# A change to a kernel

A Trainium2 kernel in raw Bass. Each change is traced through the code before it is run; then its result is given, and at the end why.

## The inputs

From the reference program:

~~~python
D_MODEL = 1024
BATCH = 1
SEQ = 512
DEPTH = 1
HEAD_DIM = 64
D_MIX = D_MODEL
A_HEADS = D_MIX // 2 // HEAD_DIM
A_KV = A_HEADS // 4
B_HEADS = D_MIX // 2 // HEAD_DIM
B_KV = B_HEADS // 4
D_A = A_HEADS * HEAD_DIM
D_B = B_HEADS * HEAD_DIM
KV_A = A_KV * HEAD_DIM
KV_B = B_KV * HEAD_DIM
N_HEADS_TOTAL = A_HEADS + B_HEADS
SWA_WINDOW = 128
ATTN_BLOCK = 128
CMP_LEN = 32
CMP_STRIDE = 16
CMP_HIDDEN = 256
SEL_LEN = 64
SEL_TOPK = 16
NSA_WINDOW = 512
NSA_Q_CHUNK = 32
N_NSA_BRANCHES = 3
N_BUCKETS = 32
MAX_DISTANCE = 128
FORCE_BONUS = 1e4
EPS = 1e-6
PROJ_SIZES = (D_A, KV_A, KV_A, D_A,
              D_B, KV_B, KV_B, KV_B, KV_B, KV_B, KV_B, D_B, B_HEADS * N_NSA_BRANCHES)
D_PROJ = sum(PROJ_SIZES)
CONV_WIDTH = D_MODEL
CONV_K = 3
RET_HEADS = 4
RET_QK_DIM = D_MODEL // RET_HEADS
RET_V_DIM = 2 * RET_QK_DIM
RET_QK = RET_HEADS * RET_QK_DIM
RET_V = RET_HEADS * RET_V_DIM
CHUNK = 128
ROPE_BASE = 10000.0
D_FF = -(-8 * D_MODEL // (3 * 256)) * 256
def setup_inputs(seed=0):
    out = dict(first_inputs(seed))
    for name, value in second_inputs(seed + 1).items():
        if name != "x":
            out[name + "_2"] = value
    return out
def setup_inputs(seed=0):
    import zlib
    import numpy as np
    out = dict(_drawn_inputs(seed))
    spreads = {}
    factors = {'b_ada': 8.0,
     'norm_gain': 3.95,
     'b_nsa_gate': 8.0,
     'q_gain_a': 8.0,
     'k_gain_a': 8.0,
     'sinks': 32.564,
     'q_gain_b': 8.0,
     'k_gain_cmp': 8.0,
     'k_gain_sel': 8.0,
     'k_gain_win': 8.0,
     'cmp_pos_k': 8.0,
     'w_cmp_k1': 3.727,
     'w_cmp_k2': 3.877,
     'rel_bias': 2.795,
     'g_ret_2': 14.527,
     'g_ffn_2': 5.334}
    for name, (base, spread) in spreads.items():
        noise = np.random.default_rng([zlib.crc32(name.encode()), seed]).standard_normal(out[name].shape)
        drawn = base * np.exp(spread * noise) if base else spread * noise
        out[name] = __import__('jax').numpy.asarray(drawn.astype(out[name].dtype))
    for name, factor in factors.items():
        out[name] = (out[name] * factor).astype(out[name].dtype)
    return out
~~~

## The kernel

This version passes the check below. Parts that the changes do not touch are left out, as marked.

~~~python
from contextlib import ExitStack
import numpy as np
import concourse.bass as bass
from concourse import mybir
F32 = mybir.dt.float32
F32R = mybir.dt.float32r
ACT = mybir.ActivationFunctionType
ALU = mybir.AluOpType
AX = mybir.AxisListType.X
P = 128
S = 512
NI = S // P
D = 1024
KT = D // P
SLOTS = 4
AHEAD = 2
HD = 64
EPS = 1e-6
BIG = 1e30
LINE = 384
NC_PAD = 32
CMP_T = 16
RET_HEADS = 4
STRIP = S + (NI - 1) * P
D_FF = 2816
FT = D_FF // P
KC, VC, KS, VS, KW, VW, KA, VA, QA, QB, ZA, ZB = 0, 1, 2, 3, 4, 5, 6, 7, 8, 12, 16, 20
ROW_OUTS = 6
ROW_COL = 1792
IN_COLS = [512, 640]
Q_COLS = [0, 1280]
Z_COLS = [768, 2560]
GB_COL = 3072
GA_COL, GR_COL = 9216, 10240
V_C, V_ADA, V_NORM, V_CONV, V_RET, V_MIX, V_FFN, V_FIN, V_GAIN = 0, 8, 32, 40, 64, 80, 88, 96, 104
N_VEC = 110
VEC_DMAS, SMALL_DMAS = 3, 26
X_ORDER = (6, 7, 0, 1, 2, 3, 4, 5)
X_ACT = 6
PHASE_OUTS = (16, 9, KT, 3 * KT, 2 * KT, 4 * RET_HEADS, 16 + KT, KT, KT, 2 * FT, KT)
PHASE_UNITS = (KT + 10, 9, KT, 3 * KT, 2 * KT, 8 * RET_HEADS, 16 + KT, 2 * KT, KT, 2 * FT, 3 * KT)
_, U_Z, U_WO, U_CONV, U_YA, U_QKV, U_GATE, U_YR, U_O, U_FF, U_DOWN = (
    sum(PHASE_UNITS[:n]) for n in range(len(PHASE_UNITS)))
_, O_Z, O_WO, O_CONV, O_YA, O_QKV, O_GATE, O_YR, O_O, O_FF, O_DOWN = (
    sum(PHASE_OUTS[:n]) for n in range(len(PHASE_OUTS)))
N_OUTS = sum(PHASE_OUTS)
U_KA, U_Q = KT, KT + 2
U_OF = U_Z - ZA
NORM_TILES = [QA, QA + 1, QA + 2, QA + 3, QB, QB + 1, QB + 2, QB + 3, KA, KS, KW]
NORM_GAINS = [0, 0, 0, 0, 1, 1, 1, 1, 2, 4, 5]
NORM_GROUPS = [(0, 4), (4, 8), (8, 11)]
STATS_IN = {(16, 1): (0, 1), (17, 0): (2,), (17, 1): (3,), (17, 2): (4, 5), (18, 0): (6,), (18, 1): (7,), (18, 2): (8,),
            (19, 0): (9,), (19, 1): (10,)}
HMS_AT = {17: 0, 18: 1, 19: 2}
CS_BANK = (4, 1)
CONVERT_AT = 61
GB_AT = 7
VAL_AT = 4
U_LAST = U_Z + 8
BCAST_AT = {18: (0, 1), 19: (2, 3), 20: (4, 5), 21: (6, 7), 22: (8,), 23: (9, 10)}
NORM_O = [O_WO, O_O, O_DOWN]
FIN_ORDER = (1, 2, 3, 0)
MIX_TILES = ((0,), (1, 2), (3, 4), (5,), (6,), (7,), (), ())
FFN_TILES = ((0, 1), (2, 3, 4), (5, 6, 7), ())
RS_BANK = [(O_QKV + j) % 4 for j in range(4)]
N_GROUPS = 3 * NI
N_ATT = 8 * N_GROUPS
STEPS = N_ATT + 9
TAIL_LAST = N_ATT + 5
class Step:
    def __init__(self, s):
        self.group, n = divmod(s, 8)
        self.i, self.branch = divmod(self.group, 3)
        self.j, self.g = divmod(n, 2)
        self.head = 4 * self.g + self.j
        blocks = self.i + 1 if self.branch else min(2, self.i + 1)
        self.width = P * blocks
        self.first_block = self.i + 1 - blocks
def norm_group(t):
    return [a <= t < b for a, b in NORM_GROUPS].index(True)
def att(s):
    return Step(s)
def tails_at(s):
    return [(i, half) for i in range(NI) for half in range(2)
            if s == (24 * i + 29 + half if i < NI - 1 else 24 * i + 13 + 16 * half)]
class Own:
    def __init__(self, eng, sem):
        self.eng, self.sem, self.base, self.n, self.it, self.per = eng, sem, 0, 0, None, 0
    def __call__(self, ins):
        ins.then_inc(self.sem, 1)
        self.n += 1
        return ins
    def wait(self):
        v = self.base + self.n
        self.eng.wait_ge(self.sem, v if self.it is None else self.it * self.per + v)
    def begin(self, it, per, first=0):
        self.base += self.n
        self.n, self.it, self.per = 0, it, per
        self.base -= first * per
        self.first = first
    def end(self, count):
        assert self.n == self.per, (self.n, self.per)
        self.base += self.first * self.per + count * self.per
        self.n, self.it = 0, None
def at(it, per, base):
    return base if it is None else it * per + base
def hybrid_block(nc, x, c, w_ada, b_ada, norm_gain, w_in, b_nsa_gate, q_gain_a, k_gain_a, sinks,
# ... lines 108 to 111 left out
    line_dram = nc.dram_tensor("bias_line", [16, 16, LINE], F32).ap()
    x1_dram = nc.dram_tensor("x1_spill", [P, KT, S], F32).ap()
    with ExitStack() as stack:
        KB = 1024
        BASE = 16512
        def sb(name, shape, kb, dt=F32):
            return nc.alloc_sbuf_tensor_at(name, shape, dt, offset=BASE + int(kb * KB))
        def sem(name):
            return stack.enter_context(nc.semaphore(name))
# ... lines 121 to 124 left out
        def const(name, shape, dt=F32):
            t = sb(name, shape, c_at[0] / KB, dt)
            c_at[0] += (int(np.prod(shape[1:])) * 4 + 31) // 32 * 32
            return t
# ... lines 129 to 132 left out
        ones1 = const("ones1", [P, 1])
        half_sel = const("half_select", [P, 2])
        minus_half = const("minus_half", [P, 1])
        csilu = const("csilu", [P, 8])
# ... lines 137 to 166 left out
        coef = const("coefficient", [P, 2, 8])
        assert c_at[0] <= 56 * KB, c_at
        cos_t = sb("cos", [P, S], 56)
        sin_t = sb("sin", [P, S], 58)
        R = 60
        x_t = sb("x_t", [P, KT, S], R + 131)
        x_tok = sb("x_tok", [P, NI, D], R)
        x_r = sb("x_rstd", [P, KT, S], R)
        t_h = sb("t_h", [P, 2, S], R + 95)
        ada = sb("w_ada_shift_scale", [P, 4, KT, 2, P], R + 16)
        ada_g = sb("w_ada_gate", [P, 2, 2, D], R + 112)
        acc = sb("ada_sum", [P, 2, 2, 2, P], R + 99)
        acc_g = sb("ada_sum_gate", [P, D], R + 44)
        line = sb("bias_lines", [P, LINE], 58)
        rel_wide = sb("rel_bias_wide", [97, 8, 16], R + 89)
        rs_row = sb("rstd_row", [P, S], R + 128)
        vec = sb("vec", [P, P], R + 93)
        vec2 = sb("vec2", [2 * CMP_T, P], R + 94)
        sqx = sb("sqx", [P, D], R + 83)
        onehot = sb("onehot", [97, LINE], R + 87)
        band_a = sb("band_a", [P, 8, 256], R)
        band_b = sb("band_b", [P, 8, S], R + 8)
        w1 = sb("w_cmp1", [P, CMP_T, 256], R + 24)
        shifted = sb("shifted", [P, 2, S], R + 40)
        xp = sb("cmp_in", [P, CMP_T, 2, NC_PAD], R + 44)
# ... lines 192 to 261 left out
        ps = nc.alloc_psum_tensor("ps", [P, 8, S], F32)
# ... lines 263 to 278 left out
        ada_in = [sem(f"ada_in{k}") for k in range(4)]
        nrm = {n: sem(n) for n in ("x_done xh_done xl_done xsq_done ss_done nst_mm ms_done rs_done nbc_mm rb_done t_done h_done l_done").split()}
        k_group0 = (ka0[:], proj[:, KC], proj[:, VC])
        def gate_of(branch):
            return gates[:].rearrange("p i (h b) -> p i h b", b=3)[:, :, :, branch]
        def pe_unit(pe, it, per, u, per_o, o, mov_hi, mov_lo, kts=KT, k0=0, first=True, last=True,
                    hi_sem=None, lo_sem=None, base=0, last_apart=False, hi_at=None,
                    between=None):
# ... lines 287 to 304 left out
        def loads_of(u):
            return u // SLOTS + 1
        def act_convert(act, it, per, u, kts=KT):
            slot = u % SLOTS
            act.wait_ge(raw_in[slot], at(it, 4 * per, 16 * loads_of(u)))
            if u >= SLOTS:
                act.wait_ge(unit_done, at(it, per, u - 3))
            act.activation(whi[:, slot, 0:kts], raw[:, slot, 0:kts], ACT.Copy).then_inc(hi_done, 1)
        def dve_convert(dve, it, per, u, kts=KT):
            slot = u % SLOTS
            dve.wait_ge(hi_done, at(it, per, u + 1))
            nc.vector.tensor_tensor(wlo[:, slot, 0:kts], raw[:, slot, 0:kts], whi[:, slot, 0:kts].bitcast(F32),
                                    ALU.subtract).then_inc(lo_done, 1)
        def heads_of(t, u, kk, order):
            return half_rows(t, u)[:, kk].rearrange(f"p ({order} d) -> p j g d", g=2, j=4)
        def act_convert_q(act, u):
            act.wait_ge(raw_in[u % SLOTS], 16 * loads_of(u))
            act.wait_ge(unit_done, u - 3)
            for kk in range(2):
                ins = act.activation(heads_of(whi, u, kk, "j g"), heads_of(raw, u, kk, "g j"), ACT.Copy)
            ins.then_inc(hi_done, 1)
        def dve_convert_q(dve, u):
            dve.wait_ge(hi_done, u + 1)
            for kk in range(2):
                ins = nc.vector.tensor_tensor(heads_of(wlo, u, kk, "j g"), heads_of(raw, u, kk, "g j"),
                                              heads_of(whi, u, kk, "j g").bitcast(F32), ALU.subtract)
            ins.then_inc(lo_done, 1)
        def convert_at(conv, conv_q, eng, u):
            if U_Q <= u < U_Z:
                conv_q(eng, u)
            else:
                conv(eng, None, 0, u, ROW_OUTS if u < KT else KT)
        def act_out(act, it, per, u, dst, o, func, scale=1.0):
            count = at(it, per, u + 1)
            apart(act, it)
            act.wait_ge(unit_done, count)
            act.activation(dst, ps[:, o % 4], func, scale=scale).then_inc(evac, 1)
        def apart(eng, it):
            if it is not None:
                eng.wait_ge(hi_done, 1)
        def half_rows(t, u):
            return t[:, u % SLOTS].rearrange("p k n -> p (k n)").rearrange("p (a n) -> p a n", a=2)
        def tile_of(t, it, per, n):
            if it is None:
                return t[:, n]
            return t[:, bass.ds(it * per + n, 1)].rearrange("p a n -> p (a n)")
        def act_at(t):
            return (t - 4) % FT
        def col_of(t, it, per, n):
            return t[:, n:n + 1] if it is None else t[:, bass.ds(it * per + n, 1)]
# ... lines 355 to 366 left out
        def _(sp):
            for first, src in ((V_C, c), (V_ADA, b_ada), (V_NORM, norm_gain)):
                n = src.shape[1] // P
                sp.dma_start(vec[first:first + n, :], src.rearrange("a (m p) -> (a m) p", p=P)).then_inc(m["vec_in"], 16)
            def load_ada(u):
                for part in range(2):
                    n = part * D + u * P
                    sp.dma_start(ada[:, u % 4, :, part], w_ada_v[:, :, n:n + P]).then_inc(ada_in[u % 4], 16)
            x_v = x[0].rearrange("(i p) d -> p i d", p=P)
            sp.dma_start(x_tok[:, 0:2], x_v[:, 0:2]).then_inc(m["x_in"], 16)
            sp.dma_start(x_tok[:, 2:4], x_v[:, 2:4]).then_inc(m["x_in2"], 16)
            load_ada(0)
            def load(it, per, u, src, kts=KT):
                slot = u % SLOTS
                if u >= SLOTS:
                    converted = at(it, per, u - 3)
                    apart(sp, it)
                    sp.wait_ge(hi_done, converted)
                    sp.wait_ge(lo_done, converted)
                sp.dma_start(raw[:, slot, 0:kts], src).then_inc(raw_in[slot], 16)
            def load_rows(u, src):
                sp.wait_ge(hi_done, u - 3)
                sp.wait_ge(lo_done, u - 3)
                sp.dma_start(half_rows(raw, u), src).then_inc(raw_in[u % SLOTS], 16)
            for u in range(KT):
                if u >= 4:
                    sp.wait_ge(m["ada_done"], u - 3)
                if u:
                    load_ada(u)
                if u >= SLOTS:
                    sp.wait_ge(hi_done, u - 3)
                    sp.wait_ge(lo_done, u - 3)
                block_rows = w_in_v[:, u, ROW_COL:ROW_COL + ROW_OUTS * P].rearrange("p (j n) -> p j n", n=P)
                sp.dma_start(raw[:, u % SLOTS, 0:ROW_OUTS], block_rows).then_inc(raw_in[u % SLOTS], 16)
            for n, a in enumerate(IN_COLS):
                load(None, 0, U_KA + n, w_in_v[:, :, a:a + P])
            for n in range(8):
                a, c2 = Q_COLS[n // 4], n % 4
                load_rows(U_Q + n, w_in_v[:, 2 * c2:2 * c2 + 2, a:a + 512])
                if n % 2 == 0:
                    rows2 = n // 2
                    if rows2 >= 2:
                        sp.wait_ge(m["adag_done"], rows2 - 1)
                    sp.dma_start(ada_g[:, rows2 % 2], w_ada_v[:, n:n + 2, 2048:3072]).then_inc(ada_in[rows2], 16)
            for n in range(9):
                z = min(n, 7)
                a = GB_COL + 24 - P if n == GB_AT else Z_COLS[z // 4] + (z % 4) * P
                load(None, 0, U_Z + n, w_in_v[:, :, a:a + P])
            def wide(n):
                return bass.ds(n, P)
            for k in range(KT):
                load(None, 0, U_WO + k, w_out_v[:, :, k * P:(k + 1) * P])
            for t in range(KT):
                for n, off in enumerate((0, 2048, 1024)):
                    load(None, 0, U_CONV + 3 * t + n, w_in2_v[:, :, off + t * P:off + (t + 1) * P])
            with sp.Fori(0, 4) as it:
                for t in range(2):
                    load(it, 4, U_YA + 2 * t, w_in2_v[:, :, wide(it * 256 + GA_COL + t * P)])
# ... lines 425 to 449 left out
            for n, i in enumerate(FIN_ORDER):
                sp.wait_ge(m["fin_a"], n + 1)
                sp.wait_ge(m["fin_d"], n + 1)
                sp.dma_start(out[0].rearrange("(i p) d -> p i d", p=P)[:, i], out_tok[:, i]).then_inc(m["out_done"], 16)
            sp.wait_ge(m["out_done"], 16 * NI)
        @block.gpsimd
        def _(pool):
# ... lines 457 to 482 left out
            own.wait()
            g.memset(ones1[:], 1.0).then_inc(m["consts"], 1)
            def rsqrt(dst, src, n, parts=P):
                return g.tensor_tensor(dst, src, minus_half[0:parts, :].to_broadcast([parts, n]), ALU.pow)
            pool.wait_ge(m["rms_in"], 1)
            rsqrt(rstd[:], msq[:], NI).then_inc(m["rms_rs"], 1)
            def small(dst, src, name):
                pool.dma_start(dst, src).then_inc(m[name], 16)
            def rows(dst, first, src):
                small(dst[first:first + src.shape[0], :], src, "small_in")
            for head, src in enumerate((q_gain_a, q_gain_b, k_gain_a, k_gain_cmp, k_gain_sel, k_gain_win)):
# ... lines 494 to 510 left out
            pool.dma_start(line_copies, line[:].unsqueeze(1).to_broadcast([P, 2, LINE])).then_inc(m["line_out"], 16)
            pool.wait_ge(m["ada_done"], KT)
            pool.wait_ge(m["hl_done"], KT)
            def load_w1(n, w):
                pool.dma_start(w1[:], w[0].rearrange("(q p) d -> p q d", p=P)).then_inc(m["w1_in"], 16)
# ... lines 516 to 539 left out
            def norm_rs(q):
                pool.wait_ge(nrm["ms_done"], q + 1)
                rsqrt(rstd[:], msq[:], NI).then_inc(nrm["rs_done"], 1)
# ... lines 543 to 548 left out
            g.iota(delta[:], [[1, STRIP]], base=-(NI - 1) * P, channel_multiplier=-1,
                   allow_small_or_imprecise_dtypes=True).then_inc(m["delta_done"], 1)
            pool.wait_ge(m["spill_done"], 16)
            for h in range(RET_HEADS):
# ... lines 553 to 567 left out
        def _(act):
            a = nc.scalar
            act.wait_ge(m["col_done"], 1)
            a.activation(csilu[:], col[:, V_C:V_C + 8], ACT.Silu).then_inc(m["csilu_done"], 1)
            for i in (0, 2):
                act.wait_ge(m["x_in" if i < 2 else "x_in2"], 16)
                if i:
                    act.wait_ge(m["sumsq_done"], 1)
                a.activation(sqx[:], x_tok[:, i], ACT.Square, accum_out=sumsq[:, i:i + 1]).then_inc(m["sumsq_done"], 1)
            for n, k in enumerate(X_ORDER[:X_ACT]):
                act.wait_ge(m["x_tr"], n + 1)
                a.activation(x_t[:, k], ps[:, k], ACT.Copy).then_inc(m["x_ev"], 1)
            def modulation(k):
                act.wait_ge(m["mod_mm"], k + 1)
                sums = ps[:, 6, 448 + 2 * k:450 + 2 * k]
                a.activation(mod[:, k:k + 1], sums[:, 0:1], ACT.Identity,
                             bias=col[:, V_ADA + k:V_ADA + k + 1]).then_inc(m["mod_done"], 1)
                a.activation(s1[:, k:k + 1], sums[:, 1:2], ACT.Identity, bias=mod[:, 8 + k:9 + k],
                             scale=col[:, V_NORM + k:V_NORM + k + 1]).then_inc(m["mod_done"], 1)
            def ada_products(u):
                act.wait_ge(ada_in[u % 4], 32 * (u // 4 + 1))
                act.wait_ge(m["mod_mm"], u - 1)
                for k in range(2):
                    a.activation(acc[:, u % 2, k], ada[:, u % 4, k], ACT.Copy,
                                 scale=csilu[:, k:k + 1]).then_inc(m["ada_first"], 1)
            act.wait_ge(m["rms_bc"], 1)
            a.activation(rs_row[:], ps[:, 7], ACT.Copy).then_inc(m["row_done"], 1)
            act_convert(act, None, 0, 0, ROW_OUTS)
            modulation(0)
            for k in range(KT):
                if k:
                    modulation(k)
                act.wait_ge(m["xr_done"], k + 1)
                act.wait_ge(m["mod_done"], 2 * k + 2)
                shift, scale = mod[:, k:k + 1], s1[:, k:k + 1]
                a.activation(h_hi[:, k], x_r[:, k], ACT.Identity, bias=shift, scale=scale).then_inc(m["hh_done"], 1)
                if k >= 2:
                    act.wait_ge(m["hl_done"], k - 1)
                a.activation(t_h[:, k % 2], x_r[:, k], ACT.Identity, bias=shift, scale=scale).then_inc(m["th_done"], 1)
                if k == 1:
                    act.wait_ge(m["line_mm"], 1)
                    a.activation(line[:], ps[:, 7, 0:LINE], ACT.Copy).then_inc(m["line_ev"], 1)
                if k == 0:
                    act_convert(act, None, 0, 1, ROW_OUTS)
                if k + 2 < KT:
                    ada_products(k + 2)
                act_convert(act, None, 0, k + AHEAD, ROW_OUTS if k + AHEAD < KT else KT)
            for o in range(ROW_OUTS):
                if o < ROW_OUTS - 1:
                    act.wait_ge(m["kv_mm"], o + 1)
                else:
                    act.wait_ge(unit_done, KT)
                a.activation(proj[:, o], ps[:, o], ACT.Copy).then_inc(evac, 1)
            for u in range(U_KA, U_Z):
                convert_at(act_convert, act_convert_q, act, u + AHEAD)
                if u < U_Q:
# ... lines 624 to 629 left out
            def square_head(t):
                if t >= 4:
                    act.wait_ge(m["st_mm"], t - 3)
                else:
                    act.wait_ge(evac, NORM_TILES[t] + 1)
                a.activation(proj[:, 20 + t % 4], proj[:, NORM_TILES[t]], ACT.Square).then_inc(m["sq_done"], 1)
            act.wait_ge(m["adag_done"], 4)
            for n in range(16, 24):
# ... lines 638 to 670 left out
                else:
                    act.wait_ge(m["csub_done"], 1)
                    a.activation(sc[:], sc[:], ACT.Exp, scale=-1.0).then_inc(m["cexp_done"], 1)
                    act_out(act, None, 0, n + U_OF, gb_t[:], n, ACT.Copy)
            act.wait_ge(m["ctr_mm"], 1)
            a.activation(pt[:, 0], ps[:, 2], ACT.Copy).then_inc(m["cpt_a"], 1)
            act.wait_ge(m["gb_add"], 1)
            a.activation(gates[:], gates[:], ACT.Exp, scale=-1.0).then_inc(m["gb_done"], 1)
            for n, t in enumerate((VA, VS, VW)):
                act.wait_ge(m["vt_mm"], n + 1)
# ... lines 681 to 709 left out
            def square(q, k, t, o):
                act.wait_ge(nrm["x_done"], q * KT + k + 1)
                a.activation(t[:, 2 + o % 2], x_t[:, k], ACT.Square).then_inc(nrm["xsq_done"], 1)
            def gain_round(q, k, gain, dst):
                act.wait_ge(nrm["x_done"], q * KT + k + 1)
                a.activation(dst[:, k], x_t[:, k], ACT.Copy, scale=col[:, gain + k:gain + k + 1]).then_inc(nrm["xh_done"], 1)
            def rows_out(q):
                act.wait_ge(nrm["nbc_mm"], q + 1)
                a.activation(rb[:, 0], ps[:, 5], ACT.Copy).then_inc(nrm["rb_done"], 1)
                a.activation(rb[:, 1], ps[:, 5], ACT.Square).then_inc(nrm["rb_done"], 1)
            def round_norm(q, k, dst, t):
                act.wait_ge(nrm["t_done"], q * KT + k + 1)
                a.activation(dst[:, k], t[:, k % 2], ACT.Copy).then_inc(nrm["h_done"], 1)
            for k in range(KT):
                act_convert(act, None, 0, U_WO + k + AHEAD)
# ... lines 725 to 737 left out
            for t in range(KT):
# ... lines 739 to 742 left out
                if t == 1:
                    act.wait_ge(m["lgt_done"], 1)
                    a.activation(lt[:, 1], lt[:, 0], ACT.Exp, scale=-1.0).then_inc(m["lgexp_done"], 1)
            act.wait_ge(m["spill_done"], 16)
            def ret_out(h):
                for t in range(4):
                    act.wait_ge(m["rpv_mm"], 4 * h + t + 1)
                    a.activation(ret[:, 4 * h + t], ps[:, 4 + t], ACT.Copy).then_inc(m["ret_ev"], 1)
            for h in range(RET_HEADS):
                for k in range(8):
# ... lines 753 to 763 left out
                    if k in (3, 5):
                        dst = q_hi if k == 3 else k_hi
                        act.wait_ge(m["rot_done"], 2 * h + (k - 1) // 2)
                        for t in range(2):
                            a.activation(dst[:, t], rot_o[:, t], ACT.Copy).then_inc(m["qkh_done"], 1)
                    if k == 6:
                        for j in range(4):
# ... lines 771 to 836 left out
                    square(2, t, tt, O_DOWN + t)
            act.wait_ge(nrm["rs_done"], 3)
            for n, i in enumerate(FIN_ORDER):
                act.wait_ge(m["fin_mm"], n + 1 if i else 2 * NI)
                a.activation(out_tok[:, i, 0:512], ps[:, 4 + i], ACT.Copy, scale=rstd[:, i:i + 1]).then_inc(m["fin_a"], 1)
        @block.vector
        def _(dve):
            v = nc.vector
            own = Own(dve, m["dve_own"])
            dve.wait_ge(m["col_t"], 1)
            v.tensor_copy(col[:, 0:V_CONV], ps[:, 7, 0:V_CONV]).then_inc(m["col_done"], 1)
            def ada_sum(u, ks):
                if ks[0] == 0:
                    dve.wait_ge(ada_in[u % 4], 32 * (u // 4 + 1))
                for k in ks:
                    dst, src = acc[:, u % 2, k % 2], ada[:, u % 4, k]
                    if k < 2 and u < 2:
                        v.tensor_scalar(dst, src, csilu[:, k:k + 1], None, ALU.mult).then_inc(m["ada_step"], 1)
                    if k < 2:
                        continue
                    if k < 4 and u >= 2:
                        dve.wait_ge(m["ada_first"], 2 * (u - 2) + k - 1)
                    else:
                        dve.wait_ge(m["ada_step"], 8 * u + k - 1 if u < 2 else 6 * u + k + 1)
                    v.scalar_tensor_tensor(out=dst, in0=src, scalar=csilu[:, k:k + 1], in1=dst, op0=ALU.mult,
                                           op1=ALU.add).then_inc(m["ada_step"], 1)
                if ks[-1] == KT - 1:
                    dve.wait_ge(m["ada_step"], 8 * u + 8 if u < 2 else 6 * u + 10)
                    v.tensor_tensor(acc[:, u % 2, 0], acc[:, u % 2, 0], acc[:, u % 2, 1], ALU.add).then_inc(m["ada_done"], 1)
            dve.wait_ge(m["csilu_done"], 1)
            own(v.scalar_tensor_tensor(out=mod[:, 8:16], in0=col[:, V_ADA + 8:V_ADA + 16], scalar=1.0,
                                       in1=col[:, V_NORM:V_NORM + 8], op0=ALU.add, op1=ALU.mult))
            for i in (1, 3):
                dve.wait_ge(m["x_in" if i < 2 else "x_in2"], 16)
                own.wait()
                own(v.tensor_tensor_reduce(t_h[:].rearrange("p a n -> p (a n)"), x_tok[:, i], x_tok[:, i], 1.0, 0.0, ALU.mult,
                                           ALU.add, sumsq[:, i:i + 1]))
            own.wait()
            dve.wait_ge(m["sumsq_done"], 2)
            v.tensor_scalar(msq[:], sumsq[:], 1.0 / D, EPS, ALU.mult, ALU.add).then_inc(m["rms_in"], 1)
            for n, k in enumerate(X_ORDER[X_ACT:]):
                dve.wait_ge(m["x_tr"], X_ACT + n + 1)
                v.tensor_copy(x_t[:, k], ps[:, k]).then_inc(m["x_ev2"], 1)
            ada_sum(0, range(KT))
            def x_rstd(k):
                dve.wait_ge(m["row_done"], 1)
                at_k = X_ORDER.index(k)
                if at_k < X_ACT:
                    dve.wait_ge(m["x_ev"], at_k + 1)
                else:
                    dve.wait_ge(m["x_ev2"], at_k - X_ACT + 1)
                v.tensor_tensor(x_r[:, k], x_t[:, k], rs_row[:], ALU.mult).then_inc(m["xr_done"], 1)
            x_rstd(0)
            dve_convert(dve, None, 0, 0, ROW_OUTS)
            ada_sum(1, range(KT))
            dve_convert(dve, None, 0, 1, ROW_OUTS)
            for u in range(KT):
                if u and u < KT - 1:
                    ada_sum(u + 1, range(KT))
                dve.wait_ge(m["th_done"], u + 1)
                v.tensor_tensor(h_lo[:, u], t_h[:, u % 2], h_hi[:, u].bitcast(F32), ALU.subtract).then_inc(m["hl_done"], 1)
                if u < KT - 1:
                    x_rstd(u + 1)
                dve_convert(dve, None, 0, u + 2, ROW_OUTS if u + 2 < KT else KT)
            dve.wait_ge(m["small_in"], 16 * SMALL_DMAS)
            own(v.tensor_scalar(nsink[:], nsink[:], -1.0, None, ALU.mult))
            for u in range(U_KA, U_Z):
                convert_at(dve_convert, dve_convert_q, dve, u + AHEAD)
                if u == U_KA:
                    dve.wait_ge(m["col_t"], 2)
                    own(v.tensor_copy(col[:, V_CONV:N_VEC], ps[:, 7, V_CONV:N_VEC]))
# ... lines 908 to 912 left out
                if c is not None:
                    dve.wait_ge(ada_in[c], 64 + 16)
                    for k in (2 * c, 2 * c + 1):
                        src = ada_g[:, c % 2, k % 2]
                        if k == 0:
                            own(v.tensor_scalar(acc_g[:], src, csilu[:, 0:1], None, ALU.mult))
                            continue
                        own.wait()
                        if k and k % 2 == 0:
                            dve.wait_ge(m["adag_done"], c)
                        ins = v.scalar_tensor_tensor(out=acc_g[:], in0=src, scalar=csilu[:, k:k + 1],
                                                     in1=acc_g[:], op0=ALU.mult, op1=ALU.add)
                        if k % 2 == 0:
# ... lines 926 to 1038 left out
            def compressed_branch(i):
                dve.wait_ge(m["co_mm"], i + 1)
                v.tensor_tensor(ob[:, i].rearrange("p (h d) -> p h d", h=8),
                                ps[:, 4 + i].rearrange("p (h d) -> p h d", h=8),
                                ccoef[:, i].unsqueeze(2).to_broadcast([P, 8, HD]), ALU.mult).then_inc(m["co_done"], 1)
            for s in range(STEPS):
                if s < N_ATT:
                    u = att(s)
                    G = s // 8
# ... lines 1048 to 1131 left out
            def norm_ms(q):
                dve.wait_ge(nrm["nst_mm"], q + 1)
                v.tensor_scalar(msq[:], ps[:, 4, 0:NI], 1.0 / D, EPS, ALU.mult, ALU.add).then_inc(nrm["ms_done"], 1)
            def norm_tile(q, k, gain, t):
                if k == 0:
                    dve.wait_ge(nrm["rb_done"], 2 * q + 2)
                if k >= 2:
                    dve.wait_ge(nrm["l_done"], q * KT + k - 1)
                v.scalar_tensor_tensor(out=t[:, k % 2], in0=x_t[:, k], scalar=col[:, gain + k:gain + k + 1], in1=rb[:, 0],
                                       op0=ALU.mult, op1=ALU.mult).then_inc(nrm["t_done"], 1)
            def norm_rest(q, k, t, lo, hi):
                dve.wait_ge(nrm["h_done"], q * KT + k + 1)
                v.tensor_tensor(lo[:, k], t[:, k % 2], hi[:, k].bitcast(F32), ALU.subtract).then_inc(nrm["l_done"], 1)
# ... lines 1145 to 1227 left out
                def rotate(x):
                    for n, (x0, x1, op) in enumerate(((cos_t, sin_t, ALU.subtract), (sin_t, cos_t, ALU.add))):
                        if n:
                            own.wait()
                        own(v.tensor_tensor(rot_t[:, 0], x[:, 0], x0[:], ALU.mult))
                        own(v.tensor_tensor(rot_t[:, 1], x[:, 1], x1[:], ALU.mult))
                        own.wait()
                        ins = v.tensor_tensor(rot_o[:, n], rot_t[:, 0], rot_t[:, 1], op)
                        if n == 0:
                            own(ins)
                        else:
                            ins.then_inc(m["rot_done"], 1)
                def rest(hi, lo, base):
                    for t in range(2):
                        dve.wait_ge(m["qkh_done"], 4 * h + base + t + 1)
                        v.tensor_tensor(lo[:, t], rot_o[:, t], hi[:, t].bitcast(F32), ALU.subtract).then_inc(m["qkl_done"], 1)
                def p_mult(j):
                    if j >= 2:
                        dve.wait_ge(m["pl_done"], 4 * h + j - 1)
                    dve.wait_ge(m["rs_mm"], 4 * h + j + 1)
                    cut = (NI - 1 - j) * P
                    v.scalar_tensor_tensor(out=p_f[:, j % 2], in0=ps[:, RS_BANK[j]], scalar=0.0625,
                                           in1=strip[:, cut:cut + S], op0=ALU.mult, op1=ALU.mult).then_inc(m["pm_done"], 1)
                def p_rest(j):
                    dve.wait_ge(m["ph_done"], 4 * h + j + 1)
                    v.tensor_tensor(p_lo[:, j], p_f[:, j % 2], p_hi[:, j].bitcast(F32), ALU.subtract).then_inc(m["pl_done"], 1)
# ... lines 1254 to 1283 left out
                        def v_rest(j):
                            dve.wait_ge(m["vh_done"], 4 * h + j + 1)
                            v.scalar_tensor_tensor(out=v_lo[:, j], in0=ps[:, 4 + j], scalar=v_mean[:, j:j + 1],
                                                   in1=v_hi[:, j].bitcast(F32), op0=ALU.add,
                                                   op1=ALU.subtract).then_inc(m["vl_done"], 1)
# ... lines 1289 to 1309 left out
                        def ret_rest(t):
                            dve.wait_ge(m["rh_done"], 4 * h + t + 1)
                            v.tensor_tensor(ret_lo[:, 4 * h + t], (val2, val3)[t % 2][:],
                                            ret_hi[:, 4 * h + t].bitcast(F32), ALU.subtract).then_inc(m["rl_done"], 1)
# ... lines 1314 to 1386 left out
        def _(pe):
            def trans(dst, src, parts=P):
                return pe.transpose(dst, src, ident[0:parts, 0:parts])
            def blk(i):
                return slice(i * P, (i + 1) * P)
            def row_on_half(g, bank, cols, src, parts=P):
                wide = src.to_broadcast([parts, HD])
                if g == 0:
                    return trans(ps[0:HD, bank, cols], wide, parts)
                return pe.matmul(ps[HD:P, bank, cols], wide, ident[0:parts, 0:parts], start=True, stop=True)
            pe.wait_ge(m["consts"], 1)
            pe.wait_ge(m["vec_in"], VEC_DMAS * 16)
# ... lines 1399 to 1404 left out
                    if i == NI - 1:
                        mm.then_inc(m["x_tr"], 1)
            def rows_bc(bank):
                for i in range(NI):
                    mm = trans(ps[:, bank, blk(i)], rstd[:, i:i + 1].to_broadcast([P, P]))
                return mm
            def column_sums(bank, src, n, first=0):
                for q in range(n):
                    mm = pe.matmul(ps[:, bank, q:q + 1], src[:, blk(first + q)], ones1[:],
                                   start=True, stop=True)
                return mm
            def mod_sums(u):
                pe.wait_ge(m["ada_done"], u + 1)
                for part in range(2):
                    mm = pe.matmul(ps[:, 6, 448 + 2 * u + part:449 + 2 * u + part], acc[:, u % 2, 0, part], ones1[:],
                                   start=True, stop=True)
                mm.then_inc(m["mod_mm"], 1)
            pe.wait_ge(m["x_ev"], 2)
            pe.wait_ge(m["rms_rs"], 1)
            rows_bc(7).then_inc(m["rms_bc"], 1)
            mod_sums(0)
            for u in range(KT):
                pe.wait_ge(hi_done, u + 1)
                pe.wait_ge(m["hh_done"], u + 1)
                if u == KT - 1:
                    pe.wait_ge(lo_done, u + 1)
                passes = ((whi, h_hi), (wlo, h_hi), (whi, h_lo))
                if u < KT - 1:
                    for n, (w, h) in enumerate(passes):
                        if n == 1:
                            pe.wait_ge(lo_done, u + 1)
# ... lines 1436 to 1438 left out
                        for j in range(ROW_OUTS):
                            if u == 0 and n == 0:
                                at_j = X_ORDER.index(j)
                                if at_j < X_ACT:
                                    pe.wait_ge(m["x_ev"], at_j + 1)
                                else:
                                    pe.wait_ge(m["x_ev2"], at_j - X_ACT + 1)
                            mm = pe.matmul(ps[:, j], w[:, u % SLOTS, j], h[:, u], start=u == 0 and n == 0, stop=False)
                else:
                    for j in range(ROW_OUTS):
# ... lines 1449 to 1458 left out
                if u == 0:
# ... lines 1460 to 1462 left out
                    pe.matmul(ps[:, 7, 0:LINE], rel_wide[:].rearrange("p c h -> p (c h)"), onehot[:], start=True,
                              stop=True).then_inc(m["line_mm"], 1)
            pe.wait_ge(m["line_ev"], 1)
            pe.wait_ge(m["small_in"], SMALL_DMAS * 16)
# ... lines 1467 to 1491 left out
            def head_stats(t):
                pe.wait_ge(m["sq_done"], t + 1)
                for i in range(NI):
                    mm = pe.matmul(ps[:, 4, 8 * t + 2 * i:8 * t + 2 * i + 2], proj[:, 20 + t % 4, blk(i)], half_sel[:],
                                   start=True, stop=True)
                mm.then_inc(m["st_mm"], 1)
            def cmp_hidden(n, c0):
                for c in range(2):
                    for q in range(CMP_T):
                        mm = pe.matmul(ps[:, 7, c0 + 64 * c:c0 + 64 * c + 64], w1[:, q, blk(c)],
                                       xp[:, q].rearrange("p g n -> p (g n)"), start=q == 0, stop=q == CMP_T - 1)
                mm.then_inc(m["c1_mm"], 1)
            def compressed_scores():
                pe.wait_ge(m["qk_done"], 8)
                pe.wait_ge(m["kcmp_done"], 2)
                pe.wait_ge(m["hms_done"], 3)
                pe.wait_ge(evac, O_Z + 6)
                for i in range(NI):
                    for j in range(4):
                        c = (i % 2) * 256 + j * 2 * NC_PAD
                        mm = pe.matmul(ps[:, CS_BANK[i // 2], c:c + 2 * NC_PAD], proj[:, QB + j, blk(i)],
                                       kcz[:].rearrange("p g n -> p (g n)"), start=True, stop=True)
                mm.then_inc(m["cs_mm"], 1)
            def stats_in(n, part):
                for t in STATS_IN.get((n, part), ()):
                    if t in (4, 8):
                        pe.wait_ge(m["hms_done"], t // 4)
                    head_stats(t)
            for n in range(16, 24):
# ... lines 1521 to 1532 left out
                if n == 18:
                    pe.wait_ge(m["kcsq_done"], 1)
                    pe.matmul(ps[0:NC_PAD, 7, 448:450], kc_sq[:], half_sel[:], start=True, stop=True).then_inc(m["kst_mm"], 1)
                if n == 20:
                    pe.wait_ge(m["krs_done"], 1)
# ... lines 1538 to 1561 left out
            def before_attention(part):
                if part == 0:
# ... lines 1564 to 1572 left out
                    return
                pe.wait_ge(m["qk_done"], len(NORM_TILES))
                pe.wait_ge(m["vbd_done"], 8)
                for n, t in enumerate((VA, VS, VW)):
# ... lines 1577 to 1580 left out
            def compressed_out():
                pe.wait_ge(m["cpt_a"], 1)
                pe.wait_ge(m["cpt_d"], 1)
                pe.wait_ge(m["gb_add"], 1)
                pe.wait_ge(m["vt_ev"], 3)
                for i in range(NI):
                    for g in range(2):
                        mm = pe.matmul(ps[:, 4 + i, 256 * g:256 * g + 256], pt[:, g, blk(i)], vbd[:, g], start=True, stop=True)
                    mm.then_inc(m["co_mm"], 1)
            def out_unit(tokens, parts):
                slot = U_WO % SLOTS
                for n in parts:
                    w, y = ((whi, y_hi), (wlo, y_hi), (whi, y_lo))[n]
                    for k in range(KT):
                        mm = pe.matmul(ps[:, O_WO % 4, tokens], w[:, slot, k], y[:, k, tokens],
                                       start=n == 0 and k == 0, stop=n == 2 and k == KT - 1)
                return mm
            def early_out(part):
                if part == 0:
                    pe.wait_ge(hi_done, U_WO + 1)
                    pe.wait_ge(lo_done, U_WO + 1)
                    pe.wait_ge(m["yl_done"], 2 * (NI - 1))
                    out_unit(slice(0, S - P), (0,))
                else:
                    out_unit(slice(0, S - P), (1, 2))
            for s in range(STEPS):
                if s < N_ATT:
# ... lines 1608 to 1614 left out
                    pe.matmul(ps[:, 1 - s % 2, 0:u.width], proj[:, q, blk(u.i)],
                              keys[:, u.first_block * P:u.first_block * P + u.width],
                              start=True, stop=True).then_inc(m["s_mm"], 1)
                    if s == 0:
                        compressed_out()
# ... lines 1620 to 1656 left out
            def norm_sums(q, scratch):
                pe.wait_ge(nrm["ss_done"], q * (KT + 1) + KT + 1)
                for i in range(NI):
                    mm = pe.matmul(ps[:, 4, i:i + 1], scratch[:, 4, blk(i)], ones1[:], start=True, stop=True)
                mm.then_inc(nrm["nst_mm"], 1)
            def norm_rows(q):
                pe.wait_ge(nrm["rs_done"], q + 1)
                rows_bc(5).then_inc(nrm["nbc_mm"], 1)
# ... lines 1665 to 1697 left out
            def scores(h):
                pe.wait_ge(m["qkl_done"], 4 * h + 4)
                for j in range(4):
                    for n, (k, q) in enumerate(((k_hi, q_hi), (k_lo, q_hi), (k_hi, q_lo))):
                        for t in range(2):
                            mm = pe.matmul(ps[:, RS_BANK[j]], k[:, t, blk(j)], q[:, t], start=n == 0 and t == 0,
                                           stop=n == 2 and t == 1)
                    mm.then_inc(m["rs_mm"], 1)
            def read_out(h):
                for t in range(4):
                    for n, (w, p) in enumerate(((v_hi, p_hi), (v_lo, p_hi), (v_hi, p_lo))):
                        for j in range(NI):
                            if t == 0:
                                pe.wait_ge(m[("ph_done", "vl_done", "pl_done")[n]], 4 * h + j + 1)
                                if n == 0:
                                    pe.wait_ge(m["vl_done"], 4 * h + 1)
                                    pe.wait_ge(m["vh_done"], 4 * h + j + 1)
                            mm = pe.matmul(ps[:, 4 + t], w[:, j, blk(t)], p[:, j], start=n == 0 and j == 0,
                                           stop=n == 2 and j == NI - 1)
                    mm.then_inc(m["rpv_mm"], 1)
# ... lines 1718 to 1766 left out
            def back(half, i):
                for k in range(4):
                    mm = trans(ps[:, 4 * (1 - half) + i, blk(k)], y_out[:, 4 * half + k, blk(i)])
                mm.then_inc(m["fin_mm"], 1)
# ... lines 1771 to 1780 left out
_INS = ['x', 'c', 'w_ada', 'b_ada', 'norm_gain', 'w_in', 'b_nsa_gate', 'q_gain_a', 'k_gain_a', 'sinks', 'q_gain_b',
# ... lines 1782 to 1784 left out
_OUTS = [((1, S, D), 'float32')]
# ... lines 1786 to 1798 left out
def rope_tables():
    pos = np.arange(S, dtype=np.float32)
    freqs = np.power(np.float32(10000.0), -np.arange(0, 256, 2, dtype=np.float32) / np.float32(256))
    ang = (pos[None, :] * freqs[:, None].astype(np.float32)).astype(np.float32)
    return np.cos(ang).astype(np.float32), np.sin(ang).astype(np.float32)
def kernel(**inputs):
# ... lines 1805 to 1812 left out
    for name, value in [(name, inputs[name]) for name in _INS] + shape_only:
        a = _np.ascontiguousarray(value)
        arrays[f"in_{name}_dram"] = a
        args.append(nc.dram_tensor(f"in_{name}_dram", a.shape, _mybir.dt.from_np(a.dtype), kind="ExternalInput").ap())
    for i, (shape, dtype) in enumerate(_OUTS):
        dt = _mybir.dt.from_np(_np.dtype(dtype))
        args.append(nc.dram_tensor(f"out_{i}_dram", shape, dt, kind="ExternalOutput").ap())
# ... lines 1820 to 1823 left out
~~~

## The check

Each version is built for the chip and then run in the instruction-level simulator with its race detector on. The run must end, and the outputs must be finite and agree with the reference within bounds. A version can fail by a data race, a semaphore race, a deadlock, NaN or inf, wrong values, a read of memory that it has not written, or a refusal by the build. The simulator fills memory that was never written with NaN and refuses most reads of bytes that still belong to an earlier tile.

## Change 1, to the kernel above

~~~diff
--- before.py
+++ after.py
@@ -37,6 +37,7 @@
 VEC_DMAS, SMALL_DMAS = 3, 26
 X_ORDER = (6, 7, 0, 1, 2, 3, 4, 5)
 X_ACT = 6
+FIRST_ACT = (3, 2)
 PHASE_OUTS = (16, 9, KT, 3 * KT, 2 * KT, 4 * RET_HEADS, 16 + KT, KT, KT, 2 * FT, KT)
 PHASE_UNITS = (KT + 10, 9, KT, 3 * KT, 2 * KT, 8 * RET_HEADS, 16 + KT, 2 * KT, KT, 2 * FT, 3 * KT)
 _, U_Z, U_WO, U_CONV, U_YA, U_QKV, U_GATE, U_YR, U_O, U_FF, U_DOWN = (
@@ -176,6 +177,7 @@
         ada = sb("w_ada_shift_scale", [P, 4, KT, 2, P], R + 16)
         ada_g = sb("w_ada_gate", [P, 2, 2, D], R + 112)
         acc = sb("ada_sum", [P, 2, 2, 2, P], R + 99)
+        acc_a = sb("ada_products", [P, 3, 2, P], R + 103)
         acc_g = sb("ada_sum_gate", [P, D], R + 44)
         line = sb("bias_lines", [P, LINE], 58)
         rel_wide = sb("rel_bias_wide", [97, 8, 16], R + 89)
@@ -391,6 +393,8 @@
             for u in range(KT):
                 if u >= 4:
                     sp.wait_ge(m["ada_done"], u - 3)
+                    if u < 6:
+                        sp.wait_ge(m["ada_first"], sum(FIRST_ACT[:u - 3]))
                 if u:
                     load_ada(u)
                 if u >= SLOTS:
@@ -579,7 +583,7 @@
                 a.activation(x_t[:, k], ps[:, k], ACT.Copy).then_inc(m["x_ev"], 1)
             def modulation(k):
                 act.wait_ge(m["mod_mm"], k + 1)
-                sums = ps[:, 6, 448 + 2 * k:450 + 2 * k]
+                sums = ps[:, 5:7, 448] if k == 0 else ps[:, 6, 448 + 2 * k:450 + 2 * k]
                 a.activation(mod[:, k:k + 1], sums[:, 0:1], ACT.Identity,
                              bias=col[:, V_ADA + k:V_ADA + k + 1]).then_inc(m["mod_done"], 1)
                 a.activation(s1[:, k:k + 1], sums[:, 1:2], ACT.Identity, bias=mod[:, 8 + k:9 + k],
@@ -590,8 +594,15 @@
                 for k in range(2):
                     a.activation(acc[:, u % 2, k], ada[:, u % 4, k], ACT.Copy,
                                  scale=csilu[:, k:k + 1]).then_inc(m["ada_first"], 1)
+            def first_products(u):
+                act.wait_ge(ada_in[u], 32)
+                if u:
+                    act.wait_ge(m["mod_mm"], u)
+                for k in range(FIRST_ACT[u]):
+                    a.activation(acc_a[:, k], ada[:, u, k], ACT.Copy, scale=csilu[:, k:k + 1]).then_inc(m["ada_first"], 1)
             act.wait_ge(m["rms_bc"], 1)
             a.activation(rs_row[:], ps[:, 7], ACT.Copy).then_inc(m["row_done"], 1)
+            first_products(0)
             act_convert(act, None, 0, 0, ROW_OUTS)
             modulation(0)
             for k in range(KT):
@@ -608,6 +619,7 @@
                     act.wait_ge(m["line_mm"], 1)
                     a.activation(line[:], ps[:, 7, 0:LINE], ACT.Copy).then_inc(m["line_ev"], 1)
                 if k == 0:
+                    first_products(1)
                     act_convert(act, None, 0, 1, ROW_OUTS)
                 if k + 2 < KT:
                     ada_products(k + 2)
@@ -846,23 +858,21 @@
             dve.wait_ge(m["col_t"], 1)
             v.tensor_copy(col[:, 0:V_CONV], ps[:, 7, 0:V_CONV]).then_inc(m["col_done"], 1)
             def ada_sum(u, ks):
-                if ks[0] == 0:
-                    dve.wait_ge(ada_in[u % 4], 32 * (u // 4 + 1))
-                for k in ks:
-                    dst, src = acc[:, u % 2, k % 2], ada[:, u % 4, k]
-                    if k < 2 and u < 2:
+                dve.wait_ge(ada_in[u % 4], 32 * (u // 4 + 1))
+                steps = sum(KT - n for n in FIRST_ACT[:u]) + 6 * max(u - 2, 0)
+                for n, k in enumerate(ks):
+                    dst, src = acc[:, u % 2, n % 2], ada[:, u % 4, k]
+                    if n < 2 and u < 2:
                         v.tensor_scalar(dst, src, csilu[:, k:k + 1], None, ALU.mult).then_inc(m["ada_step"], 1)
-                    if k < 2:
                         continue
-                    if k < 4 and u >= 2:
-                        dve.wait_ge(m["ada_first"], 2 * (u - 2) + k - 1)
+                    if n < 2:
+                        dve.wait_ge(m["ada_first"], sum(FIRST_ACT) + 2 * (u - 2) + n + 1)
                     else:
-                        dve.wait_ge(m["ada_step"], 8 * u + k - 1 if u < 2 else 6 * u + k + 1)
+                        dve.wait_ge(m["ada_step"], steps + n - 1)
                     v.scalar_tensor_tensor(out=dst, in0=src, scalar=csilu[:, k:k + 1], in1=dst, op0=ALU.mult,
                                            op1=ALU.add).then_inc(m["ada_step"], 1)
-                if ks[-1] == KT - 1:
-                    dve.wait_ge(m["ada_step"], 8 * u + 8 if u < 2 else 6 * u + 10)
-                    v.tensor_tensor(acc[:, u % 2, 0], acc[:, u % 2, 0], acc[:, u % 2, 1], ALU.add).then_inc(m["ada_done"], 1)
+                dve.wait_ge(m["ada_step"], steps + len(ks))
+                v.tensor_tensor(acc[:, u % 2, 0], acc[:, u % 2, 0], acc[:, u % 2, 1], ALU.add).then_inc(m["ada_done"], 1)
             dve.wait_ge(m["csilu_done"], 1)
             own(v.scalar_tensor_tensor(out=mod[:, 8:16], in0=col[:, V_ADA + 8:V_ADA + 16], scalar=1.0,
                                        in1=col[:, V_NORM:V_NORM + 8], op0=ALU.add, op1=ALU.mult))
@@ -877,7 +887,7 @@
             for n, k in enumerate(X_ORDER[X_ACT:]):
                 dve.wait_ge(m["x_tr"], X_ACT + n + 1)
                 v.tensor_copy(x_t[:, k], ps[:, k]).then_inc(m["x_ev2"], 1)
-            ada_sum(0, range(KT))
+            ada_sum(0, range(FIRST_ACT[0], KT))
             def x_rstd(k):
                 dve.wait_ge(m["row_done"], 1)
                 at_k = X_ORDER.index(k)
@@ -888,11 +898,11 @@
                 v.tensor_tensor(x_r[:, k], x_t[:, k], rs_row[:], ALU.mult).then_inc(m["xr_done"], 1)
             x_rstd(0)
             dve_convert(dve, None, 0, 0, ROW_OUTS)
-            ada_sum(1, range(KT))
+            ada_sum(1, range(FIRST_ACT[1], KT))
             dve_convert(dve, None, 0, 1, ROW_OUTS)
             for u in range(KT):
                 if u and u < KT - 1:
-                    ada_sum(u + 1, range(KT))
+                    ada_sum(u + 1, range(2, KT))
                 dve.wait_ge(m["th_done"], u + 1)
                 v.tensor_tensor(h_lo[:, u], t_h[:, u % 2], h_hi[:, u].bitcast(F32), ALU.subtract).then_inc(m["hl_done"], 1)
                 if u < KT - 1:
@@ -1414,10 +1424,23 @@
                                    start=True, stop=True)
                 return mm
             def mod_sums(u):
+                products = FIRST_ACT[u] if u < 2 else 0
+                out = [ps[:, 5 + part, 448:449] if u == 0 else ps[:, 6, 448 + 2 * u + part:449 + 2 * u + part]
+                       for part in range(2)]
+                if u == 0:
+                    pe.wait_ge(m["x_ev2"], KT - X_ACT)
+                    pe.wait_ge(m["ada_first"], products)
+                    for part in range(2):
+                        for k in range(products):
+                            pe.matmul(out[part], acc_a[:, k, part], ones1[:], start=k == 0, stop=False)
                 pe.wait_ge(m["ada_done"], u + 1)
+                if u == 1:
+                    pe.wait_ge(m["ada_first"], sum(FIRST_ACT))
                 for part in range(2):
-                    mm = pe.matmul(ps[:, 6, 448 + 2 * u + part:449 + 2 * u + part], acc[:, u % 2, 0, part], ones1[:],
-                                   start=True, stop=True)
+                    if u == 1:
+                        for k in range(products):
+                            pe.matmul(out[part], acc_a[:, k, part], ones1[:], start=k == 0, stop=False)
+                    mm = pe.matmul(out[part], acc[:, u % 2, 0, part], ones1[:], start=products == 0, stop=True)
                 mm.then_inc(m["mod_mm"], 1)
             pe.wait_ge(m["x_ev"], 2)
             pe.wait_ge(m["rms_rs"], 1)
~~~

### Trace

1. The hunks in order.
- `FIRST_ACT = (3, 2)` is a new constant.
- `acc_a` is a new [128, 3, 2, 128] fp32 tensor at R+103.
- SP adds an `ada_first` wait before reloading `ada` for u = 4 and 5.
- `modulation(0)` reads `ps[:, 5:7, 448]`, which is banks 5 and 6.
- `first_products` is new on ACT. It reads `ada` slots 0 and 1, writes `acc_a` and increments `ada_first`. It is called twice.
- `ada_sum` gets new `ada_step` and `ada_first` counts, with the ranges 3..7, 2..7 and then 2..7.
- `mod_sums` adds matmuls over `acc_a` for u = 0 and 1, and moves the u = 0 outputs to banks 5 and 6.

2. Space. `acc` takes 2·2·2·128·4 = 4096 bytes, R+99 to R+103. `acc_a` takes 3·2·128·4 = 3072 bytes, R+103 to R+106. `ada_g` begins at R+112, `t_h` ends at R+99, and `ada` spans R+16 to R+48. No printed early tensor covers R+103 to R+106. The declarations of lines 192 to 261 are left out, so a later tensor there cannot be excluded. The printed Q and K evacuations come after `act.wait_ge(unit_done, KT)`, long after the last `acc_a` read in `mod_sums(1)`.

3. Does `first_products(0)` read `csilu` before ACT's own Silu has landed? No direct wait stands on ACT, and being issued earlier on the queue would not prove completion. But ACT waits `rms_bc`. PE gives it after `rms_rs`, Pool gives `rms_rs` after `rms_in`, and DVE issues the `rms_in` instruction after `dve.wait_ge(m["csilu_done"], 1)`. That chain carries the completion. The `ada` data is covered by `act.wait_ge(ada_in[u], 32)`, which is both DMAs in full.

4. Can 32 on `ada_in[0]` or `ada_in[1]` be met by other loads? The next increments are the loads for u = 4 and 5. SP issues those only after `ada_done` 1 or 2 (the DVE reads) and `ada_first` 3 or 5 (the ACT reads). These waits also close the overwrite of slots 0 and 1. For u = 6, slot 2 needs `ada_done` 3. DVE reached that only after its waits on `ada_first` 6 and 7, so ACT's products for u = 2 are finished; u = 7 follows likewise.

5. Count of `ada_first`. ACT issues three in `first_products(0)`, two in `first_products(1)` inside k = 0, then `ada_products(2)` after that. For u = 2, DVE waits 5+0+0+1 = 6 and then 7. For u = 7 it waits 5+10+1 = 16 and 17. The total is 5+12 = 17. The counts agree.

6. Count of `ada_step`. u = 0 makes 5 steps, u = 1 makes 6, and each later u makes 6. The bases are 0, 5, 11, 17 and so on, as `steps` gives. At u = 0, n = 2 waits for 1, which is step n = 0, the writer of the same `acc` half; n = 4 waits for 3. The final add waits for 5. At u = 2, n = 2 waits for 12, the first step of that u; the end waits for 17. At u = 7 the base is 11+30 = 41 and the end is 47. All same-engine reads after writes are therefore waited for, as the Trainium skill's VectorE page requires.

7. Are the terms complete? At u = 0, ACT holds k = 0, 1, 2 and DVE holds k = 3 to 7. At u = 1 the split is 0, 1 and 2 to 7. From u = 2, ACT writes `acc[:, u % 2, 0]` and `[..., 1]`, and DVE adds k = 2 to 7 with n % 2 selecting the same halves. Each k appears once.

8. Reuse of buffers. `first_products(1)` overwrites `acc_a[:, 0:2]` after `mod_mm` 1. That increment sits on the last matmul of `mod_sums(0)`, and matmuls complete in program order, so all its reads are done. `ada_products(u)` still waits `mod_mm` u-1, which releases `acc[:, u % 2]` from `mod_sums(u - 2)`. DVE's accumulating writes follow `ada_first`.

9. PSUM accumulation. At u = 0 both groups are open together, part 0 in bank 5 and part 1 in bank 6. The PSUM page of the Trainium skill says a starting matmul clears the bits of its whole bank in the quadrants written; with separate banks neither start harms the other. The last matmul has `start=False` at the same column and adds. At u = 1 both parts are in bank 6, but part 0 is started, accumulated and stopped before part 1 starts. Clearing bits leaves its data. For u ≥ 2, `products` is 0 and `start` is true.

10. Bank ownership. Bank 5 held an x transpose. `X_ORDER[6:]` is (4, 5), so DVE evacuates bank 5, and PE waits `x_ev2` ≥ KT − X_ACT = 2. Bank 6 is the first ACT evacuation, covered by `x_ev` ≥ 2.
Does the projection at u = 0, j = 5 overwrite `ps[:, 5, 448]` before `modulation(0)` reads it, or collide with that read? PE waits `hh_done` ≥ 1 first, and ACT issues that activation after `mod_done` ≥ 2, so both reads are complete.

11. Is the call of `mod_sums(1)` ordered with the bank 6 read? The call is in a left-out line. The printed loop places each u behind `hh_done` u+1, which for u = 0 follows both reads of `modulation(0)`. The unseen call position is not changed by the diff.

12. Operands. `ps[:, 5:7, 448]` is [128, 2] with step 512 along the partition; each slice is [128, 1], legal for an ACT read. `acc_a[:, k, part]` is a [128, 128] stationary operand, `ones1` is [128, 1], and the output is [128, 1]. ACT copies [128, 2, 128] to the same shape with a per-partition scale, the form that `ada_products` uses with matching shapes.

13. Cycles of waits. PE signals `rms_bc`, then waits `ada_first` 3 in `mod_sums(0)`. ACT needs only `rms_bc` and the first ada load. DVE's `ada_sum(0)` precedes its `row_done` wait. ACT's `first_products(1)` needs `mod_mm` 1, already waited in `modulation(0)`, and the ada load of u = 1, which SP issues without a new wait. SP's new wait at u = 4 for 3 precedes a wait on `hi_done` 1, which ACT produces just after `first_products(0)`; u = 5 pairs likewise with `act_convert` of unit 1. PE's wait for 5 needs only ACT's k = 0 body, whose remaining input `xr_done` 1 comes from DVE before `ada_sum(1)`. No cycle closes.

14. Weighing. The riskiest new access is column 448 of bank 5, borrowed between the x evacuation and the projection. It is closed by `pe.wait_ge(m["x_ev2"], KT - X_ACT)` before the write and by `pe.wait_ge(m["hh_done"], u + 1)` after the read. The residue is the unprinted placement around R+103. The forecast is that the version passes.

Verdict before the run: it passes the check (chance of passing: 88 in 100).

### Result

The version passed the check.

## Why change 1 passed

A near version failed with a data race:

~~~text
RaceCondition: Single-core race (core 0)
WRITE(w_ada_shift_scale_97) without proper synchronization with prior op READ(w_ada_shift_scale_97) which is Activation instruction #11, but this WRITE is only synchronized with Activation instructions through #3. The current op is SDMA packets on HWDGE queue of SP (qSPDynamicHW) engines 0,1,2,3,4,5,6,7,8,9,10,11,12,13,14,15 (#17 on engine 0).
Prior Instruction I-1174 : ACT Activation wait:S[ada_in0]>=32 out=[dt.float32@ada_products_100_set:[[768, 128], [1, 256]]] in=[dt.float32@w_ada_shift_scale_97_set:[[8192, 128], [1, 256]], 0, dt.float32@csilu_59_set:[[8, 128], [1, 1]], 0] func=ActivationFunctionType.Copy  update:S[ada_first]++1
[cut]
~~~

From that version to this one:

~~~diff
--- before.py
+++ after.py
@@ -394,4 +394,6 @@
                 if u >= 4:
                     sp.wait_ge(m["ada_done"], u - 3)
+                    if u < 6:
+                        sp.wait_ge(m["ada_first"], sum(FIRST_ACT[:u - 3]))
                 if u:
                     load_ada(u)
~~~

The place where the near version breaks is the reuse of `ada` slots 0 and 1. SP refills them at u = 4 and 5. Before the change DVE read every k of those slots, so `sp.wait_ge(m["ada_done"], u - 3)` covered all readers. Now `first_products` makes ACT read k = 0 to 2 of slot 0 and k = 0, 1 of slot 1. `ada_sum` for u < 2 waits for none of these, so `ada_done` 1 or 2 does not prove them finished.

The added line `sp.wait_ge(m["ada_first"], sum(FIRST_ACT[:u - 3]))` waits for 3 at u = 4 and 5 at u = 5, the running counts at which the three products that read slot 0 and then the two that read slot 1 are done.

The near version lacks only that line and its `if`. Its message names I-1174, an ACT read of `w_ada_shift_scale` into `ada_products` behind `ada_in0`, which is the first product. Counting ACT's activations (one Silu, two squares, six evacuations, `rs_row`) makes it #11. The refill is ordered only through #3, the second square, which DVE awaits by `sumsq_done` 2. The write is likely the u = 4 load. SP's `hi_done` wait stands after `load_ada(u)`, too late to help.

For u = 6 and 7, DVE itself waits for ACT's products before `ada_done`. The rule comes from the message: a DMA write needs synchronization with a compute engine's prior read of the same bytes, here ACT's.

The trace in hindsight. The forecast was right. Step 4 decided it: it names "`ada_first` 3 or 5 (the ACT reads)" as what holds the overwrite of slots 0 and 1, the lines the near version lacks. Step 14 ranked bank 5 as riskiest, a place the near run does not test. One sentence of step 2 is false, without effect: the printed evacuations of o = 0 to 4, `KC`, `KS` and `KW` among them, wait for `kv_mm`, and only o = 5 waits for `unit_done` KT; those of the Q units are in lines left out. The printed ones still follow `modulation(1)` on ACT, which waits for `mod_mm` 2 and so for the last read of `acc_a`. Step 2 left open a tensor in lines 192 to 261 and step 11 the unprinted call of `mod_sums(1)`; the pass settles both for the simulator, while a chip run is not run.

To carry over. When part of the reading of a DMA-refilled buffer moves to another engine, check that the refill waits for that engine's reads too, with a count that covers each slot, unless the old reader's signal already waits for them.
